# A change to a kernel

A Trainium2 kernel in raw Bass. Each change is traced through the code before it is run; then its result is given, and at the end why.

## The inputs

From the reference program:

~~~python
D_MODEL = 1024
BATCH = 1
SEQ = 512
DEPTH = 1
CHUNK = 64
Q_BLOCK = 128
SB_HEADS = 8
SB_HEAD_DIM = 64
SB_WIDTH = SB_HEADS * SB_HEAD_DIM
SSM_WIDTH = D_MODEL // 2
SSM_GROUP = 16
SSM_GROUPS = SSM_WIDTH // SSM_GROUP
SSM_STATE = 64
DT_MIN = 1e-3
DT_MAX = 1e-1
FFN_HIDDEN = ((8 * D_MODEL // 3 + 255) // 256) * 256
IN_SPLITS = (SB_WIDTH, 2 * SB_WIDTH, 3 * SB_WIDTH, 3 * SB_WIDTH + SSM_WIDTH,
             3 * SB_WIDTH + SSM_WIDTH + D_MODEL)
IN_COLS = 3 * SB_WIDTH + SSM_WIDTH + 2 * D_MODEL
N_MOD = 6
DEEPNORM_ALPHA = (2 * DEPTH) ** 0.25
DEEPNORM_BETA = (8 * DEPTH) ** -0.25
LN_EPS = 1e-5
_first_inputs = first_inputs
_narrow_inputs = first_inputs
DEPTH_2 = 2
GLA_HEADS = 4
GLA_DK = 64
GLA_DV = 128
GLA_GATE_RANK = 16
GLA_GATE_TAU = 16.0
GLA_CHUNK = 64
DSA_HEADS = 8
DSA_HD = 64
IDX_HEADS = 4
IDX_HD = 64
TOPK_MAX = 256
ROPE_THETA = 500000.0
ROPE_FRAC_DIV = 4
SGU_CHUNK = 128
SGU_GROUPS = 8
SGU_WIDTH = D_MODEL
D_FF = 2816
CONV_W = 3
EPS = 1e-6
def setup_inputs(seed=0):
    out = dict(first_inputs(seed))
    for name, value in second_inputs(seed + 1).items():
        if name != "x":
            out[name + "_2"] = value
    for name, value in third_inputs(seed + 2).items():
        if name != "x":
            out[name + "_3"] = value
    return out
def setup_inputs(seed=0):
    import zlib
    import numpy as np
    out = dict(_drawn_inputs(seed))
    spreads = {}
    factors = {'attn_norm_2': 2.774,
     'gla_head_g_2': 5.246,
     'sgu_norm_2': 14.853,
     'ffn_norm_2': 6.357,
     'ffn_conv_b_2': 5.734}
    for name, (base, spread) in spreads.items():
        noise = np.random.default_rng([zlib.crc32(name.encode()), seed]).standard_normal(out[name].shape)
        drawn = base * np.exp(spread * noise) if base else spread * noise
        out[name] = __import__('jax').numpy.asarray(drawn.astype(out[name].dtype))
    for name, factor in factors.items():
        out[name] = (out[name] * factor).astype(out[name].dtype)
    return out
~~~

## The kernel

This version passes the check below. Parts that the changes do not touch are left out, as marked.

~~~python
import math
from contextlib import ExitStack
import numpy as np
import concourse.bass as bass
from concourse import mybir
F32 = mybir.dt.float32
F32R = mybir.dt.float32r
I32 = mybir.dt.int32
ALU = mybir.AluOpType
ACT = mybir.ActivationFunctionType
AXX = mybir.AxisListType.X
P = 128
# ... lines 13 to 15 left out
TT = T // P
# ... lines 17 to 43 left out
    parts, at = [], 0
# ... lines 45 to 84 left out
    def up(self):
        self.total += 1
        return self.handle, 1
    def at(self, k):
        return self.handle, self.base + k
class Gemm:
    def __init__(self, name, n, panels, tiles, kt, evac, ppt=1):
        self.name, self.n, self.panels, self.tiles, self.kt = name, n, panels, tiles, kt
        self.evac, self.ppt = evac, ppt
        self.ppu = len(panels)
def build_program(nc, a, out, debug=None, blocks=(1, 2, 3)):
    ctx = ExitStack()
    with ctx:
# ... lines 98 to 100 left out
        def sig(name):
            if name not in signals:
                signals[name] = Signal(ctx.enter_context(nc.semaphore(name)))
            return signals[name]
# ... lines 105 to 129 left out
        small = place("small", [P, 512])
        ps = ctx.enter_context(nc.psum_tensor("ps", [P, 8, 512], F32))
# ... lines 132 to 135 left out
        def const(name, n=P):
            return cst[:, CONST_AT[name]:CONST_AT[name] + n]
# ... lines 138 to 140 left out
        X = big(0)
        def big_words(i, at, n):
            return arena_t[:, :, :].rearrange("p k t -> p (k t)")[:, 4096 * i + at:4096 * i + at + n]
        def parts(hi, lo, first=0):
            return lambda k: (hi[:, first + k, :], lo[:, first + k, :])
        ACTS = parts(act_hi, act_lo)
        ident = const("ident")
        def kview(w):
            return w.rearrange("(k p) n -> p k n", p=P)
        def slot_view(s, kt, n, of=None):
            return (weights if of is None else of)[:, s, 0:kt * n].rearrange("p (k n) -> p k n", k=kt)
        def cols_panel(w, kt, c0, width):
            def dmas(u, s):
                return [(slot_view(s, kt, width), kview(w)[:, :, bass.ds(c0 + u * width, width)])]
# ... lines 155 to 166 left out
        def feat(name, w, kt, n, evac, c0=0):
            width = 256 if kt == 8 else 512
            tiles = [("w", i * P, P, 0) for i in range(width // P)]
            gemm(name, n, [cols_panel(w, kt, c0, width)], tiles, kt, evac)
        def tok(name, w, kt, n, evac, c0=0):
            gemm(name, n, [cols_panel(w, kt, c0, 256)], [("x", 0, 256, i) for i in range(TT)], kt, evac)
# ... lines 173 to 186 left out
        if 2 in blocks:
# ... lines 188 to 191 left out
            gemm("shared", 1, [lambda u, s: [
                (slot_view(s, KT, 256)[:, :, 64 * i:64 * i + 64], wk[:, :, c0:c0 + 64])
                for i, c0 in enumerate((2064, 2064, 2448, 2448))]],
# ... lines 195 to 231 left out
        for g in order:
            g.base, g.first_panel, g.dmas = dict(running), len(panel_list), len(g.panels[0](0, 0))
            g.marks = len(g.tiles) * g.ppu
            for u in range(g.n):
                for j, dmas in enumerate(g.panels):
# ... lines 237 to 248 left out
        def one_panel(sp, p, p_value, u):
# ... lines 250 to 252 left out
            for dst, src in info["g"].panels[info["j"]](u, info["slot"]):
                sp.dma_start(dst, src).then_inc(panel_in[info["slot"]].handle, 16)
# ... lines 255 to 304 left out
        def split_lo(dve, g, u, j):
            for jj in range(g.ppu):
# ... lines 307 to 311 left out
                nc.vector.tensor_tensor(w_lo[:, s, :], weights[:, s, :], w_hi[:, s, :].bitcast(F32), ALU.subtract)\
# ... lines 313 to 315 left out
        def width_of(g):
            return P if g.kt == HT else 256 if g.kt == KT else 512
        def mm_gemm(pe, name, x, ready=None, beside=None, operand=None):
# ... lines 319 to 333 left out
            def emit(u, j):
                kt = g.kt // g.ppu
                if ready is not None and j == 0 and isinstance(u, int):
                    s = g.first_panel % SLOTS
                    pe.wait_ge(lo_ready.handle, g.first_panel + 1)
                    wh, wl = (slot_view(s, kt, width_of(g), of) for of in (w_hi, w_lo))
                    for k in range(kt):
                        pe.wait_ge(*sig(ready).at(k + 1))
                        xh, xl = x(k)
                        for t, tile in enumerate(g.tiles):
                            o, ops = operands(tile, wh, wl, xh, xl, k, bank_of(g, j, t))
                            for n, (lhs, rhs) in enumerate(ops):
                                last = nc.tensor.matmul(o, lhs, rhs, start=k == 0 and n == 0,
                                                        stop=k == kt - 1 and n == 2)
                            if k == kt - 1:
                                last.then_inc(marks.handle, 1)
                    if beside is not None:
                        for t in range(nt):
                            beside(t)
                    return
                for t, tile in enumerate(g.tiles):
# ... lines 355 to 362 left out
                    for i in range(g.ppu):
# ... lines 364 to 367 left out
                        wh, wl = (slot_view(s, kt, width_of(g), of) for of in (w_hi, w_lo))
                        for k in range(kt):
# ... lines 370 to 373 left out
                            for n, (lhs, rhs) in enumerate(ops):
                                last = nc.tensor.matmul(o, lhs, rhs, start=kk == 0 and n == 0,
                                                        stop=kk == g.kt - 1 and n == 2)
# ... lines 377 to 380 left out
                    if beside is not None:
                        beside(u * nt + t)
# ... lines 383 to 385 left out
            else:
                units(pe, g, emit, loop=beside is None)
        def take(eng, name, signal, tiles, fn, split, extra=None, begun=False, beside=None):
            g = plan[name]
            def emit(u, j):
# ... lines 391 to 394 left out
                for t in range(len(g.tiles)):
# ... lines 396 to 398 left out
                    if beside is not None:
                        beside(u * len(g.tiles) + t)
# ... lines 401 to 403 left out
            else:
                units(eng, g, emit, loop=beside is None)
# ... lines 406 to 409 left out
        def phase(last=None):
# ... lines 411 to 413 left out
            return block
        def stepper(eng, name):
            s = sig(name)
            def step(ins):
                ins.then_inc(*s.up())
                eng.wait_ge(s.handle, s.total)
                return ins
            return step
        def bc(row, n):
            return row.rearrange("p (a t) -> p a t", a=1).broadcast_to([row.shape[0], n, row.shape[1]])
        def bl(c, n):
# ... lines 425 to 430 stand in the diff
                self.src, self.kt, self.center, self.eps, self.n = src, kt, center, eps, kt * P
# ... lines 432 to 443 stand in the diff
                    nc.tensor.matmul(ps[:, 4, :], const("ones"), self.part, start=True, stop=True)\
                      .then_inc(*sig("summed").up())
                for k in range(self.kt):
                    pe.wait_ge(*sig("squared").at(k + 1))
                    last = nc.tensor.matmul(ps[:, 5, :], const("ones"), self.SQ[:, k, :], start=k == 0,
                                            stop=k == self.kt - 1)
                last.then_inc(*sig("squares_summed").up())
# ... lines 451 to 478 stand in the diff
                step(nc.vector.reciprocal(var, var))
            def direct(self):
                return self.split and self.dst is None and self.func == ACT.Identity
            def vector_tiles(self, dve):
                Y = self.dst if self.dst is not None else self.CEN
                cur = self.CEN if self.center else self.src
                def lower(k):
                    dve.wait_ge(*sig("upper_ready").at(k + 1))
                    hi, lo = self.split[0][:, k, :].bitcast(F32), self.split[1][:, k, :]
                    if self.direct() and self.bias:
                        last = nc.vector.scalar_tensor_tensor(lo, self.CEN[:, k, :], self.bias(k), hi, ALU.add, ALU.subtract)
                    else:
                        last = nc.vector.tensor_tensor(lo, Y[:, k, :], hi, ALU.subtract)
# ... lines 492 to 507 stand in the diff
                    for k in range(self.kt):
                        if self.center:
                            act.wait_ge(*sig("centered").at(k + 1))
# ... lines 511 to 518 stand in the diff
                    for k in range(self.kt):
                        act.wait_ge(*sig("normed").at(k + 1))
                        if self.bias:
                            last = nc.scalar.activation(self.split[0][:, k, :], self.CEN[:, k, :], ACT.Identity,
                                                        bias=self.bias(k))
                        else:
                            last = nc.scalar.activation(self.split[0][:, k, :], self.CEN[:, k, :], ACT.Copy)
                        last.then_inc(*sig("upper_ready").up())
                    return
                def upper(k):
                    act.wait_ge(*sig("affine_ready").at(k + 1))
                    nc.scalar.activation(self.split[0][:, k, :], Y[:, k, :], ACT.Copy).then_inc(*sig("upper_ready").up())
                for k in range(self.kt):
                    act.wait_ge(*sig("normed").at(k + 1))
                    nc.scalar.activation(Y[:, k, :], self.CEN[:, k, :], self.func, scale=self.gain(k),
# ... lines 534 to 536 left out
                if self.split:
                    upper(self.kt - 1)
# ... lines 539 to 552 left out
        class Stats:
            def __init__(self, name, center, scratch):
                self.g, self.center, self.tiles = plan[name], center, KT
                self.DEV = [arena_t[:, scratch + i, :] for i in range(2)]
                self.SQ = [arena_t[:, scratch + 2 + i, :] for i in range(2)]
                self.part, self.squares, self.shift = rows[:, 0, :], rows[:, 1, :], rows[:, 4, :]
            def tensor(self, pe, m):
                if self.center and m == 1:
                    pe.wait_ge(sig("tile_dve").handle, self.g.base["tile_dve"] + 1)
                    nc.tensor.matmul(ps[:, 4, :], const("ones"), X[:, 0, :], start=True, stop=True)\
                      .then_inc(*sig("shift_summed").up())
            def vector(self, dve, m):
                for k in [m - 1] + [m] * (m == self.tiles - 1):
                    if k < 0 or not self.center:
                        continue
                    dve.wait_ge(sig("tile_dve").handle, self.g.base["tile_dve"] + k + 1)
                    if k == 0:
                        dve.wait_ge(*sig("shift_summed").at(1))
                        nc.vector.tensor_scalar(self.shift, ps[:, 4, :], 1.0 / P, None, ALU.mult)\
                          .then_inc(*sig("shift_ready").up())
                        dve.wait_ge(*sig("shift_ready").at(1))
                    else:
                        if k > 1:
                            dve.wait_ge(*sig("part_step").at(k - 1))
                        nc.vector.tensor_tensor(self.part, X[:, 0, :] if k == 1 else self.part, X[:, k, :], ALU.add)\
# ... lines 578 to 580 left out
                    nc.vector.tensor_tensor(self.DEV[k % 2], X[:, k, :], self.shift, ALU.subtract)\
                      .then_inc(*sig("deviated").up())
            def scalar(self, act, m):
                for k in [m - 1] + [m] * (m == self.tiles - 1):
                    if k < 0:
                        continue
                    if self.center:
# ... lines 588 to 592 left out
                    nc.scalar.activation(self.SQ[k % 2] if k else self.squares,
                                         self.DEV[k % 2] if self.center else X[:, k, :], ACT.Square)\
                      .then_inc(*sig("tile_squared").up())
            def gpsimd(self, pool):
                pool.wait_ge(*sig("tile_squared").at(1))
                for k in range(1, self.tiles):
# ... lines 599 to 601 left out
                    nc.gpsimd.tensor_tensor(self.squares, self.squares, self.SQ[k % 2], ALU.add)\
                      .then_inc(*sig("square_added").up())
        class Split:
# ... lines 605 to 608 left out
            def scalar_stats(self, act, beside=None):
                self.scalar_beside = beside
            def scalar_tiles(self, act):
                made = 0
                for src, hi, _, make, func in self.tiles:
# ... lines 614 to 616 left out
                    if func:
                        nc.scalar.activation(src, src, func).then_inc(*sig("source_func").up())
                        act.wait_ge(sig("source_func").handle, sig("source_func").total)
                    nc.scalar.activation(hi, src, ACT.Copy).then_inc(*sig("upper_ready").up())
                self.scalar_beside()
            def vector_stats(self, dve, beside=None):
                self.vector_beside = beside
            def vector_tiles(self, dve):
# ... lines 625 to 629 left out
                for k, (src, hi, lo, _, _) in enumerate(self.tiles):
                    source(k + 2)
                    dve.wait_ge(*sig("upper_ready").at(k + 1))
                    nc.vector.tensor_tensor(lo, src, hi.bitcast(F32), ALU.subtract).then_inc(*sig("lower_ready").up())
# ... lines 634 to 636 left out
        def split_tiles(src, hi, lo, make=None, func=None):
            return [(src[:, k, :], hi[:, k, :], lo[:, k, :], make and (lambda k=k: make(k)), func)
                    for k in range(src.shape[1])]
        def start():
            xtok = big(2).rearrange("p k t -> p (k t)").rearrange("p (a n) -> p a n", a=TT)
            stage = big(3).rearrange("p k t -> p (k t)")[:, 0:VTILES * P].rearrange("p (a n) -> p a n", a=VTILES)
            with phase() as block:
                pieces = []
                for name, rows_ in VECTORS:
                    src = a[name]
                    flat = src.rearrange(" ".join("abcd"[:len(src.shape)]) + " -> (" + " ".join("abcd"[:len(src.shape)]) + ")")
                    v = flat.rearrange("(r p) -> r p", p=P)
                    at, left, r0 = COLUMN[name], rows_, 0
                    while left:
                        m = min(left, P - at % P)
                        pieces.append((at // P, at % P, m, v[r0:r0 + m, :]))
# ... lines 653 to 658 stand in the diff
                    sp.dma_start(cst[:, :], a["constants"][:, 0:ncst]).then_inc(sig("loaded").handle, 16)
                    sp.dma_start(xtok, a["x"][0].rearrange("(a p) n -> p a n", p=P)).then_inc(sig("loaded").handle, 16)
                    feed(sp, None)
                    if 1 in blocks:
                        sp.wait_ge(sig("vectors").handle, 16 * len(pieces))
                        for k in range(KT):
                            sp.dma_start(big_words(4, 2048 * k, 2048), a["w_ada"][0, k * P:k * P + P, 0:2048])\
                              .then_inc(sig(f"ada_in{k}").handle, 16)
                @block.scalar
                def _(act):
                    act.wait_ge(*sig("stage_zero").at(1))
                    for tile, p0, m, src in pieces:
                        act.dma_start(stage[p0:p0 + m, tile, :], src).then_inc(sig("vectors").handle, 16)
# ... lines 672 to 674 left out
                def _(pe):
                    pe.wait_ge(sig("loaded").handle, 32)
                    for k in range(KT):
                        for i in range(TT):
                            last = nc.tensor.transpose(ps[:, k % 4, i * P:(i + 1) * P], xtok[:, i, k * P:(k + 1) * P], ident)
# ... lines 680 to 683 left out
                    for i in range(VTILES):
                        last = nc.tensor.transpose(ps[:, 4 + i // 4, (i % 4) * P:(i % 4 + 1) * P], stage[:, i, :], ident)
                    last.then_inc(*sig("turned").up())
                @block.vector
                def _(dve):
# ... lines 689 to 693 left out
                    for i in range(2):
                        nc.vector.memset(small[:, i:i + 1], 0.0).then_inc(sig("hidden_done").handle, 1)
                    dve.wait_ge(hi_ready.handle, 1)
                    nc.vector.tensor_tensor(w_lo[:, 0, :], weights[:, 0, :], w_hi[:, 0, :].bitcast(F32), ALU.subtract)\
                      .then_inc(lo_ready.handle, 1)
        def finish():
            otok = big(2).rearrange("p k t -> p (k t)").rearrange("p (a n) -> p a n", a=TT)
            with phase() as block:
                @block.tensor
                def _(pe):
                    for n in range(8):
# ... lines 705 to 707 left out
                        for k in range(4):
                            last = nc.tensor.transpose(ps[:, n % 4, k * P:(k + 1) * P],
                                                       X[:, half * 4 + k, i * P:(i + 1) * P], ident)
# ... lines 711 to 723 left out
        def products(jobs, extra=None, after=None, norm=None, center=None):
            first = plan[jobs[0][0]]
            stats = Stats(jobs[-1][0], center, 24) if center is not None else None
            def beside(name, what, eng):
                if stats is None or name != jobs[-1][0]:
                    return None
                return lambda m: what(eng, m)
            with phase() as block:
# ... lines 732 to 735 left out
                def _(pe):
                    if norm:
                        norm.tensor(pe)
                    for n, (name, x, _, _) in enumerate(jobs):
                        if norm and n == 1:
                            pe.wait_ge(sig("lower_ready").handle, sig("lower_ready").total)
                        mm_gemm(pe, name, x, "lower_ready" if norm and n == 0 else None,
                                beside(name, stats and stats.tensor, pe))
# ... lines 744 to 746 left out
                def _(act):
# ... lines 748 to 750 left out
                    for n, (name, _, who, fn) in enumerate(jobs):
                        take(act, name, "tile_act", range(len(plan[name].tiles)) if who == "act" else [], fn, split_hi,
                             begun=bool(norm) and n == 0, beside=beside(name, stats and stats.scalar, act))
                @block.vector
                def _(dve):
# ... lines 756 to 758 left out
                    for n, (name, _, who, fn) in enumerate(jobs):
                        take(dve, name, "tile_dve", range(len(plan[name].tiles)) if who == "dve" else [], fn, split_lo,
                             extra and (lambda nm, u: extra(dve, nm, u)), begun=bool(norm) and n == 0,
                             beside=beside(name, stats and stats.vector, dve))
# ... lines 763 to 765 left out
                def _(pool):
                    if after:
                        after("gpsimd", pool, None)
                    if stats:
                        stats.gpsimd(pool)
# ... lines 771 to 786 left out
        def resjob(name, x, gain=None, alpha=1.0):
            nt = len(plan[name].tiles)
            def fn(u, t, bank):
                m = u * nt + t
                xt = at_tile(X, m)
                if gain is None:
                    return nc.vector.scalar_tensor_tensor(xt, xt, alpha, ps[:, bank, :], ALU.mult, ALU.add)
                return nc.vector.scalar_tensor_tensor(xt, ps[:, bank, :], gain(m), xt, ALU.mult, ALU.add)
# ... lines 795 to 799 left out
        def ffn_phase(tag, kind, norm, taps=None, tap_bias=None, gain=None, alpha=1.0, center=True):
            g, go = plan[tag + "_in"], plan[tag + "_out"]
            b = g.base
            rj = resjob(tag + "_out", None, gain, alpha)
            mul = "hidden_mul" if kind == "conv" else "tile_dve"
            mul_rate = {"conv": 1, "swiglu": 1, "convgelu": 2}[kind]
            stats = Stats(tag + "_out", center, 8)
# ... lines 807 to 811 left out
            with phase() as block:
# ... lines 813 to 816 left out
                def _(pe):
                    norm.tensor(pe)
                    mm_gemm(pe, tag + "_in", ACTS, "lower_ready")
                    mm_gemm(pe, tag + "_out", parts(hid_hi, hid_lo), beside=lambda m: stats.tensor(pe, m),
                            operand=lambda k: (sig("hidden_done").handle, b["hidden_done"] + k + 1))
                @block.scalar
                def _(act):
# ... lines 824 to 847 left out
                    take(act, tag + "_out", None, [], None, split_hi, beside=lambda m: stats.scalar(act, m))
                @block.vector
                def _(dve):
                    norm.vector_stats(dve, lambda: split_lo(dve, g, 0, 0))
                    norm.vector_tiles(dve)
                    if gain is not None:
                        scale_residual(dve)
                    def emit(u, j):
# ... lines 856 to 884 left out
                        nc.vector.tensor_tensor(at_tile(hid_lo, u), res, at_tile(hid_hi, u).bitcast(F32), ALU.subtract)\
                          .then_inc(sig("hidden_done").handle, 1)
                    run(dve, emit)
                    take(dve, tag + "_out", "tile_dve", [0], rj[3], split_lo, beside=lambda m: stats.vector(dve, m))
                @block.gpsimd
                def _(pool):
                    stats.gpsimd(pool)
# ... lines 892 to 908 left out
        class FirstNorm(Norm):
# ... lines 910 to 913 left out
            def scalar_stats(self, act, beside=None):
                nc.scalar.activation(small[:, 0:8], cols[:, COLUMN["c"]:COLUMN["c"] + KT], ACT.Silu)\
                  .then_inc(*sig("c_ready").up())
                Norm.scalar_stats(self, act, beside)
            def vector_stats(self, dve, beside=None):
                Norm.vector_stats(self, dve, beside)
# ... lines 920 to 930 left out
        def ada_add(acc, w, k):
            c = small[:, k:k + 1]
# ... lines 933 to 935 left out
        def ada_columns(pe, acc, part):
# ... lines 937 to 976 left out
            def at(k):
                i = part * KT + k
                return mod[:, i:i + 1] if isinstance(i, int) else mod[:, bass.ds(i, 1)]
# ... lines 980 to 1060 left out
                            last = nc.vector.tensor_tensor(d, d, const("before"), ALU.mult)
# ... lines 1062 to 1089 left out
        def block1():
# ... lines 1091 to 1114 left out
            ffn_phase("ffn1", "swiglu", Norm(X, KT, True, LN_EPS, mod_col(4), mod_col(3), split=(act_hi, act_lo)),
                      gain=mod_col(5))
            normalize(X, KT, True, LN_EPS, c1("ln2_g"), c1("ln2_b"), dst=X, stats=True)
        def s5(U, YS):
# ... lines 1119 to 1137 left out
            HS = words(1, 0, 2048).rearrange("p (r j n) -> p r j n", r=2, j=NP)
# ... lines 1139 to 1157 left out
            with phase() as block:
# ... lines 1159 to 1167 left out
                def _(dve):
# ... lines 1169 to 1226 left out
                    def square(dr, di, sr, si):
# ... lines 1228 to 1265 left out
                    hr, hi = HS[:, 0, :, 1:64], HS[:, 1, :, 1:64]
# ... lines 1267 to 1354 left out
                def _(pe):
                    pe.wait_ge(*sig("dt_rows").at(1))
                    nc.tensor.transpose(ps[:, 0, 0:16], ldtw, ident[0:16, 0:16]).then_inc(*sig("dt_turned").up())
# ... lines 1358 to 1408 left out
        def gla(AQ, AK, V, ALR, W2, AR, OUT, select):
# ... lines 1410 to 1423 left out
            with phase() as block:
# ... lines 1425 to 1490 left out
                def _(dve):
# ... lines 1492 to 1501 left out
                    nc.vector.tensor_tensor(ch(DL), ch(B), point(B, 63), ALU.subtract).then_inc(*sig("decays_ready").up())
# ... lines 1503 to 1565 left out
        class SelectKeys:
# ... lines 1567 to 1569 left out
            def __init__(self, IQ, IK, NB, MASK):
# ... lines 1571 to 1576 left out
                self.top, self.cnt = small[:, 0:24], small[:, 24:27]
                self.iw = small[:, 32:48].rearrange("p (i h) -> p i h", i=TT)
            def scores(self):
                IQ, IK, NB3, NS, SC, WK, RL, iw = (self.IQ, self.IK, self.NB3, self.NS, self.SC, self.WK, self.RL,
                                                   self.iw)
                with phase() as block:
# ... lines 1583 to 1603 left out
                    def _(dve):
                        step = stepper(dve, "dve_step")
                        step(nc.vector.tensor_scalar(iw, self.NB[:, :, 64:68], 0.5, None, ALU.mult))
                        nc.vector.tensor_copy(self.MASK[:, 0:P], const("notyet"))
# ... lines 1608 to 1619 left out
                        for b in range(NB3):
                            d = SC[b][:, NS[b] - P:NS[b]]
                            step(nc.vector.tensor_tensor(d, d, const("notyet"), ALU.add))
# ... lines 1623 to 1633 left out
            def beside(self, dve, name, u):
# ... lines 1635 to 1637 left out
            def finish(self, dve, b):
# ... lines 1639 to 1647 left out
                step(nc.vector.tensor_reduce(cnt[:, b:b + 1], gt, AXX, ALU.add))
# ... lines 1649 to 1652 left out
                step(nc.vector.tensor_scalar(m, gt, 1.0, -NEG, ALU.subtract, ALU.mult))
        def sparse_attention(BQ, BK, NB, MASK, OUT):
# ... lines 1655 to 1661 left out
            mx = [small[:, 64 + 4 * i:68 + 4 * i] for i in range(2)]
            nm = [small[:, 72 + 4 * i:76 + 4 * i] for i in range(2)]
            sm = [small[:, 80 + 4 * i:84 + 4 * i] for i in range(2)]
            with phase() as block:
                @block.tensor
                def _(pe):
# ... lines 1668 to 1678 left out
                    def turn(h):
# ... lines 1680 to 1682 left out
                        for j in range(TT):
                            for i in range(j, TT):
                                last = nc.tensor.transpose(TP[:, PACK[j] + P * (i - j):PACK[j] + P * (i - j) + P],
                                                           EX[h % 2][:, MOFF[i] + j * P:MOFF[i] + j * P + P], ident)
# ... lines 1687 to 1742 left out
                def _(dve):
# ... lines 1744 to 1757 left out
                    for h in range(8):
                        dve.wait_ge(*sig("exps_ready").at(h + 1))
                        nc.vector.reciprocal(sm[h % 2], sm[h % 2]).then_inc(*sig("sums_inverted").up())
                        if h < 7:
                            masked(h + 1)
        def sgu(U, V):
# ... lines 1764 to 1766 left out
            st = small[:, 0:48].rearrange("p (i h s) -> p i h s", i=TT, h=2)
            mv = small[:, 48:56].rearrange("p (i s) -> p i s", i=TT)
            sd = small[:, 56:60]
            TMP = [f5[:, 2048:2560], f5[:, 2560:3072]]
            with phase() as block:
# ... lines 1772 to 1779 left out
                def _(pe):
                    pe.wait_ge(sig("sgu_w").handle, 16)
                    for g in range(8):
                        last = nc.tensor.transpose(ps[:, g // 4, P * (g % 4):P * (g % 4) + P], WS[:, g, :], ident)
# ... lines 1784 to 1793 left out
                def _(act):
                    act.wait_ge(*sig("variance").at(1))
                    nc.scalar.activation(sd, sd, ACT.Sqrt).then_inc(*sig("deviation").up())
                @block.vector
                def _(dve):
# ... lines 1799 to 1806 left out
                    nc.vector.tensor_scalar(sd, mv[:, :, 1], LN_EPS, None, ALU.add).then_inc(*sig("variance").up())
                    dve.wait_ge(*sig("w_turned").at(1))
                    nc.vector.tensor_tensor(WT, ps[:, 0:2, :].rearrange("p b (g t) -> p (b g) t", t=P),
                                            bc(const("upto"), 8), ALU.mult)
                    dve.wait_ge(*sig("deviation").at(1))
                    step(nc.vector.reciprocal(sd, sd))
                    for i in range(TT):
                        last = nc.vector.tensor_scalar(V[:, i, :], V[:, i, :], mv[:, i, 0:1], sd[:, i:i + 1],
                                                       ALU.subtract, ALU.mult)
                    step(last)
                    dve.wait_ge(sig("sgu_rows").handle, 48)
                    step(nc.vector.tensor_tensor(V, V, bc(GB, TT), ALU.mult))
                    nc.vector.tensor_tensor(V, V, bc(BB, TT), ALU.add).then_inc(*sig("v_normed").up())
# ... lines 1820 to 1822 left out
                        nc.vector.tensor_tensor(t.rearrange("p (i c) -> p i c", c=P),
                                                ps[:, 4 + g % 4, :].rearrange("p (i c) -> p i c", c=P),
                                                BS[:, g:g + 1, :].broadcast_to([P, TT, P]), ALU.add)\
                          .then_inc(*sig("mixed_out").up())
                        dve.wait_ge(*sig("mixed_out").at(g + 1))
                        nc.vector.tensor_tensor(U[:, g, :], U[:, g, :], t, ALU.mult)
        class HeadNorm:
            def __init__(self, heads, SQ, DIAG):
                self.heads, self.other, self.SQ, self.DIAG = heads, 4 - heads, SQ, DIAG
                self.inv = small[:, 96:112]
            def scalar(self, act):
                for h in range(4):
# ... lines 1835 to 1840 stand in the diff
                for h in range(4):
                    pe.wait_ge(*sig("heads_squared").at(h + 1))
                    for i in range(TT):
                        last = nc.tensor.matmul(ps[:, self.other, 4 * h + i:4 * h + i + 1],
                                                self.SQ[:, h, i * P:i * P + P], const("ones")[:, 0:1],
                                                start=True, stop=True)
                last.then_inc(*sig("heads_summed").up())
                for h in range(4):
                    pe.wait_ge(*sig("diagonals").at(h + 1))
                    nc.tensor.matmul(ps[:, self.other + h, :], const("ones"), self.DIAG[:, h, :], start=True, stop=True)\
                      .then_inc(*sig("inverse_spread").up())
            def vector(self, dve, take_head):
                step = stepper(dve, "dve_step")
                dve.wait_ge(*sig("heads_summed").at(1))
                nc.vector.tensor_scalar(self.inv, ps[:, self.other, 0:16], 1.0 / P, RMS_EPS, ALU.mult, ALU.add)\
                  .then_inc(*sig("variance").up())
                dve.wait_ge(*sig("deviation").at(1))
                step(nc.vector.reciprocal(self.inv, self.inv))
                for h in range(4):
                    nc.vector.tensor_tensor(self.DIAG[:, h, :].rearrange("p (i c) -> p i c", c=P), bc(ident, TT),
                                            bl(self.inv[:, 4 * h:4 * h + 4], P), ALU.mult).then_inc(*sig("diagonals").up())
                for h in range(4):
                    dve.wait_ge(*sig("inverse_spread").at(h + 1))
# ... lines 1864 to 1868 left out
        def block2():
# ... lines 1870 to 1886 left out
            products([fjob("aqk", ACTS, AQK), tjob("av", ACTS, V), fjob("ar", ACTS, AR, ACT.Silu)],
                     select.beside)
            gla(AQK[:, 0:2], AQK[:, 2:4], V, ALR, W2, AR, OA, select)
            sparse_attention(BQ, IQK[:, 2, :], NB, MASK, OB)
            products([resjob("w_o", ACTS)], center=False,
                     norm=Split(split_tiles(OA, act_hi[:, 0:4], act_lo[:, 0:4])
                                + split_tiles(OB, act_hi[:, 4:8], act_lo[:, 4:8])))
            def ffn_layer(tag, l):
                norm = Norm(X, KT, False, RMS_EPS, column("ffn_norm_2", 8 * l), split=(act_hi, act_lo), stats=True)
                ffn_phase(tag, "conv", norm, center=False, taps=conv_taps("ffn_conv_w_2", 132 * l, 44),
# ... lines 1897 to 1899 left out
            products([fjob("sgu_u", ACTS, big(3), GELU), tjob("sgu_v", ACTS, V2, GELU)],
                     norm=Norm(X, KT, False, RMS_EPS, column("sgu_norm_2", 0), split=(act_hi, act_lo), stats=True))
            sgu(big(3), V2)
            products([resjob("sgu_out", ACTS)], center=False, norm=Split(split_tiles(big(3), act_hi, act_lo)))
            ffn_layer("ffn3", 1)
            return Norm(X, KT, False, RMS_EPS, column("final_norm_2", 0), dst=X, split=(act_hi, act_lo), stats=True)
        def hgrn(Q, Fz, V, K):
            lb, om = small[:, 0:8], small[:, 8:16]
            e0, e1, mm = small[:, 16:24], small[:, 24:32], small[:, 32:40]
# ... lines 1909 to 1911 left out
            with phase() as block:
# ... lines 1913 to 1917 left out
                def _(dve):
                    step = stepper(dve, "dve_step")
                    step(nc.vector.tensor_tensor(mm, l0, l1, ALU.max))
                    step(nc.vector.tensor_tensor(e0, l0, mm, ALU.subtract))
                    nc.vector.tensor_tensor(e1, l1, mm, ALU.subtract).then_inc(*sig("logits_ready").up())
                    dve.wait_ge(*sig("logit_exps").at(1))
                    step(nc.vector.tensor_tensor(mm, e0, e1, ALU.add))
                    step(nc.vector.reciprocal(mm, mm))
# ... lines 1926 to 1938 left out
                def _(act):
                    act.wait_ge(*sig("logits_ready").at(1))
                    nc.scalar.activation(small[:, 16:32], small[:, 16:32], ACT.Exp).then_inc(*sig("logit_exps").up())
# ... lines 1942 to 1950 left out
        def hgrn_heads(Q, K, B, V, h0):
# ... lines 1952 to 1954 left out
            dec = small[:, 64:80].rearrange("p (h n) -> p h n", h=4)
# ... lines 1956 to 1966 left out
            with phase() as block:
# ... lines 1968 to 1985 left out
                def _(pool):
                    for lv in range(LEVELS):
# ... lines 1988 to 1994 left out
                        nc.gpsimd.tensor_tensor(d[:, :, 0, :], ref, b[:, :, 0, :], ALU.subtract)
                        nc.gpsimd.tensor_tensor(d[:, :, 1, :], b[:, :, 1, :], ref, ALU.subtract)\
                          .then_inc(*sig("level_diff").up())
                @block.vector
                def _(dve):
                    step = stepper(dve, "dve_step")
                    nc.vector.tensor_tensor(ch(KE), ch(B)[:, :, C - 1:C].broadcast_to([P, 16, C]), ch(B), ALU.subtract)\
# ... lines 2002 to 2022 left out
                    for lv in range(-1, LEVELS):
# ... lines 2024 to 2029 left out
                        mask = const("ident" if lv < 0 else f"level{lv}").bitcast(I32)
                        nc.vector.copy_predicated(att, bc(mask, 16), ps[:, bank:bank + 4, :].rearrange("p h (i c) -> p (h i) c", c=P))\
                          .then_inc(*sig("level_taken").up())
                    def take_head(h, head, inverse):
# ... lines 2034 to 2036 left out
                        nc.vector.tensor_tensor(Q[:, h, :], Q[:, h, :], inverse, ALU.mult)
                    norm.vector(dve, take_head)
                @block.tensor
                def _(pe):
                    pe.wait_ge(*sig("tail_ready").at(1))
                    for h in range(4):
                        for i in range(TT):
                            last = nc.tensor.transpose(ps[:, h, i * P:i * P + P], KE[:, h, i * P:i * P + P], ident)
# ... lines 2045 to 2076 left out
        def block3(norm):
# ... lines 2078 to 2111 left out
            products([resjob("out3", ACTS, alpha=ALPHA)], center=True, norm=Split(split_tiles(big(5), act_hi, act_lo)))
            norm = Norm(X, KT, True, LN_EPS, column("ln1_g_3", 0), column("ln1_b_3", 0), dst=X, split=(act_hi, act_lo),
                        stats=True)
            ffn_phase("ffn4", "convgelu", norm, taps=conv_taps("w_ffn_dw_3", 0, 22), tap_bias=column("b_ffn_dw_3", 0),
                      alpha=ALPHA)
            normalize(X, KT, True, LN_EPS, column("ln2_g_3", 0), column("ln2_b_3", 0), dst=X, stats=True)
# ... lines 2118 to 2162 left out
~~~

## The check

Each version is built for the chip and then run in the instruction-level simulator with its race detector on. The run must end, and the outputs must be finite and agree with the reference within bounds. A version can fail by a data race, a semaphore race, a deadlock, NaN or inf, wrong values, a read of memory that it has not written, or a refusal by the build. The simulator fills memory that was never written with NaN and refuses most reads of bytes that still belong to an earlier tile.

## Change 1, to the kernel above

~~~diff
--- before.py
+++ after.py
@@ -425,6 +425,8 @@
             return c.rearrange("p (a b) -> p a b", b=1).broadcast_to([c.shape[0], c.shape[1], n])
         def small_row(i):
             return rows[:, i, :]
+        def load_sqrt():
+            nc.scalar.activation(small[:, 461:462], small[:, 460:461], ACT.Sqrt)
         class Norm:
             def __init__(self, src, kt, center, eps, gain, bias=None, func=ACT.Identity, dst=None, split=None,
                          cen=24, sq=32, stats=False):
@@ -432,12 +434,23 @@
                 self.gain, self.bias, self.func, self.dst, self.split, self.stats = gain, bias, func, dst, split, stats
                 self.CEN, self.SQ = arena_t[:, cen:cen + kt, :], arena_t[:, sq:sq + kt, :]
                 self.part, self.squares, self.mean, self.var, self.shift = (rows[:, i, :] for i in range(5))
+                self.after_tiles = None
+                self.by_token, self.square, self.diag = small[:, 448:452], small[:, 452:456], self.var
+                self.inverse = ps[:, 5, :] if stats else self.var
             def tensor(self, pe):
                 if self.stats:
+                    rows_ = (self.squares, self.part, self.shift) if self.center else (self.squares,)
+                    for n, row in enumerate(rows_):
+                        for i in range(TT):
+                            last = nc.tensor.matmul(ps[:, 6, 4 * n + i:4 * n + i + 1], row[:, i * P:i * P + P],
+                                                    const("ones")[:, 0:1], start=True, stop=True)
+                    last.then_inc(*sig("squares_summed").up())
                     if self.center:
-                        nc.tensor.matmul(ps[:, 4, :], const("ones"), self.part, start=True, stop=True)
-                    nc.tensor.matmul(ps[:, 5, :], const("ones"), self.squares, start=True, stop=True)\
-                      .then_inc(*sig("squares_summed").up())
+                        nc.tensor.matmul(ps[:, 4, :], const("ones"), self.part, start=True, stop=True)\
+                          .then_inc(*sig("summed").up())
+                    pe.wait_ge(*sig("diagonals").at(1))
+                    nc.tensor.matmul(self.inverse, const("ones"), self.diag, start=True, stop=True)\
+                      .then_inc(*sig("inverse_spread").up())
                     return
                 if self.center:
                     pe.wait_ge(*sig("part_sum").at(1))
@@ -451,28 +464,45 @@
             def vector_stats(self, dve, beside=None):
                 step = stepper(dve, "norm_step")
                 n, mean, var = self.n, self.mean, self.var
-                def centre():
-                    for k in range(self.kt):
+                def centre(lo, hi):
+                    for k in range(lo, hi):
                         nc.vector.tensor_tensor(self.CEN[:, k, :], self.src[:, k, :], mean, ALU.subtract)\
                           .then_inc(*sig("centered").up())
-                if self.stats and self.center:
+                if self.stats:
+                    v, d = self.by_token, self.square
                     dve.wait_ge(*sig("squares_summed").at(1))
-                    step(nc.vector.scalar_tensor_tensor(mean, ps[:, 4, :], 1.0 / n, self.shift, ALU.mult, ALU.subtract))
-                    step(nc.vector.tensor_tensor(var, mean, mean, ALU.mult))
-                    step(nc.vector.scalar_tensor_tensor(var, ps[:, 5, :], 1.0 / n, var, ALU.mult, ALU.subtract))
-                    nc.vector.tensor_scalar(var, var, 0.0, self.eps, ALU.max, ALU.add).then_inc(*sig("variance").up())
-                    step(nc.vector.tensor_tensor(mean, mean, self.shift, ALU.add))
-                    centre()
-                else:
                     if self.center:
-                        nc.vector.tensor_reduce(self.part, self.src.rearrange("p k t -> p t k"), AXX, ALU.add)\
-                          .then_inc(*sig("part_sum").up())
+                        step(nc.vector.tensor_scalar(d, ps[:, 6, 8:12], 1.0 / P, None, ALU.mult))
+                        step(nc.vector.scalar_tensor_tensor(d, ps[:, 6, 4:8], 1.0 / n, d, ALU.mult, ALU.subtract))
+                        step(nc.vector.tensor_tensor(d, d, d, ALU.mult))
+                        step(nc.vector.scalar_tensor_tensor(v, ps[:, 6, 0:4], 1.0 / n, d, ALU.mult, ALU.subtract))
+                        nc.vector.tensor_scalar(v, v, 0.0, self.eps, ALU.max, ALU.add).then_inc(*sig("variance").up())
+                    else:
+                        nc.vector.tensor_scalar(v, ps[:, 6, 0:4], 1.0 / n, self.eps, ALU.mult, ALU.add)\
+                          .then_inc(*sig("variance").up())
+                    if self.center:
                         dve.wait_ge(*sig("summed").at(1))
                         step(nc.vector.tensor_scalar(mean, ps[:, 4, :], 1.0 / n, None, ALU.mult))
-                        centre()
-                    dve.wait_ge(*sig("squares_summed").at(1))
-                    nc.vector.tensor_scalar(var, ps[:, 5, :], 1.0 / n, self.eps, ALU.mult, ALU.add)\
-                      .then_inc(*sig("variance").up())
+                        centre(0, 2)
+                    dve.wait_ge(*sig("deviation").at(1))
+                    step(nc.vector.reciprocal(v, v))
+                    nc.vector.tensor_tensor(self.diag.rearrange("p (i c) -> p i c", c=P), bc(ident, TT), bl(v, P),
+                                            ALU.mult).then_inc(*sig("diagonals").up())
+                    if self.center:
+                        centre(2, self.kt)
+                        dve.wait_ge(*sig("centered").at(self.kt))
+                    self.after_tiles = beside
+                    dve.wait_ge(*sig("inverse_spread").at(1))
+                    return
+                if self.center:
+                    nc.vector.tensor_reduce(self.part, self.src.rearrange("p k t -> p t k"), AXX, ALU.add)\
+                      .then_inc(*sig("part_sum").up())
+                    dve.wait_ge(*sig("summed").at(1))
+                    step(nc.vector.tensor_scalar(mean, ps[:, 4, :], 1.0 / n, None, ALU.mult))
+                    centre(0, self.kt)
+                dve.wait_ge(*sig("squares_summed").at(1))
+                nc.vector.tensor_scalar(var, ps[:, 5, :], 1.0 / n, self.eps, ALU.mult, ALU.add)\
+                  .then_inc(*sig("variance").up())
                 if beside:
                     beside()
                 dve.wait_ge(*sig("deviation").at(1))
@@ -492,16 +522,18 @@
                     last.then_inc(*sig("lower_ready").up())
                 for k in range(self.kt):
                     if self.direct():
-                        last = nc.vector.scalar_tensor_tensor(self.CEN[:, k, :], cur[:, k, :], self.gain(k), self.var,
+                        last = nc.vector.scalar_tensor_tensor(self.CEN[:, k, :], cur[:, k, :], self.gain(k), self.inverse,
                                                               ALU.mult, ALU.mult)
                     else:
-                        last = nc.vector.tensor_tensor(self.CEN[:, k, :], cur[:, k, :], self.var, ALU.mult)
+                        last = nc.vector.tensor_tensor(self.CEN[:, k, :], cur[:, k, :], self.inverse, ALU.mult)
                     last.then_inc(*sig("normed").up())
                     if self.split and k >= 2:
                         lower(k - 2)
                 if self.split:
                     lower(self.kt - 2)
                     lower(self.kt - 1)
+                if self.after_tiles:
+                    self.after_tiles()
             def scalar_stats(self, act, beside=None):
                 if not self.stats:
                     cur = self.CEN if self.center else self.src
@@ -511,8 +543,10 @@
                         nc.scalar.activation(self.SQ[:, k, :], cur[:, k, :], ACT.Square).then_inc(*sig("squared").up())
                 if beside:
                     beside()
+                load_sqrt()
+                v = self.by_token if self.stats else self.var
                 act.wait_ge(*sig("variance").at(1))
-                nc.scalar.activation(self.var, self.var, ACT.Sqrt).then_inc(*sig("deviation").up())
+                nc.scalar.activation(v, v, ACT.Sqrt).then_inc(*sig("deviation").up())
             def scalar_tiles(self, act):
                 Y = self.dst if self.dst is not None else self.CEN
                 if self.direct():
@@ -653,6 +687,7 @@
                         at, left, r0 = at + m, left - m, r0 + m
                 @block.gpsimd
                 def _(pool):
+                    nc.gpsimd.memset(small[:, 460:461], 1.0)
                     nc.gpsimd.memset(stage, 0.0).then_inc(*sig("stage_zero").up())
                 @block.sync
                 def _(sp):
@@ -1835,6 +1870,7 @@
                     act.wait_ge(*sig("heads_ready").at(h + 1))
                     nc.scalar.activation(self.SQ[:, h, :], ps[:, self.heads + h, :], ACT.Square)\
                       .then_inc(*sig("heads_squared").up())
+                load_sqrt()
                 act.wait_ge(*sig("variance").at(1))
                 nc.scalar.activation(self.inv, self.inv, ACT.Sqrt).then_inc(*sig("deviation").up())
             def tensor(self, pe):
~~~

### Trace

1. Hunks in order.
- `load_sqrt()` is new: ACT reads `small[:, 460:461]` and writes `small[:, 461:462]`.
- `Norm.__init__` adds `after_tiles`, `by_token` (small 448:452), `square` (small 452:456), `diag` (row 3, the old `var`) and `inverse` (PSUM bank 5 with stats, else `var`).
- `tensor` with stats: 4 or 12 one-column matmuls into bank 6, a mean matmul into bank 4 signalled by `summed`, a wait on `diagonals`, and a spread matmul into bank 5 signalled by `inverse_spread`.
- `vector_stats`: a separate stats path on [P,4] operands, `centre(lo, hi)` in two parts, and `beside` deferred.
- `vector_tiles`: `self.var` becomes `self.inverse`, and `after_tiles` runs last.
- `scalar_stats`: `load_sqrt`, then Sqrt of `v`.
- `start`: a Pool memset of small 460. `HeadNorm.scalar`: `load_sqrt`.

2. Shapes in bank 6. `row[:, i * P:i * P + P]` is K=128, M=128; `const("ones")[:, 0:1]` is N=1. The output is [128, 1] at column 4n+i: squares in 0:4, part in 4:8, shift in 8:12. `HeadNorm.tensor` has the same orientation. Does `start=True` on each column spoil its neighbours? The Trainium skill's PSUM page says it clears bits, not data, over the zero region; every one of these groups is a single matmul, so the eleven other columns keep their values.

3. Arithmetic with center, n=1024. `shift` is ps4/P, equal on all 128 partitions, so its column sum is 128·shift and `1.0 / P` restores shift. Next, d = part/n − shift = mean − shift. Then d is squared, and v = squares/n − d². The squares are of X − shift, so this is the variance. It is clamped at 0 and eps is added. Without center, v = squares/n + eps. Both agree with the removed formulas. The mean row used to be (mean − shift) + shift; now it is ps4/n, the same quantity.

4. Spread. `diag` viewed (i c) receives ident[p,c]·v[p,i]. `bl(v, P)` is [128,4,128] and `bc(ident, TT)` is [128,4,128]. Multiplying by ones gives out[q, 128i+c] = v[c,i], which is token 128i+c. That is the layout of `row[:, i*P+c]`, so no token is permuted.

5. Handshakes, center case. PE: 12 matmuls, increment `squares_summed` to 1, matmul bank 4, `summed` 1, wait `diagonals` 1. DVE: wait `squares_summed` 1, four steps, `variance` 1, wait `summed` 1, mean step, `centre(0, 2)` raising `centered` to 2, wait `deviation` 1. ACT: `beside`, `load_sqrt`, wait `variance` 1, `deviation` 1. DVE: reciprocal step, `diagonals` 1, `centre(2, 8)`, wait `centered` 8, wait `inverse_spread` 1. PE is freed by `diagonals`, which precedes the DVE wait on `inverse_spread`. No cycle appears. Without center, `summed` and `centered` are neither raised nor awaited.

6. Same-engine reads on DVE. The Vector page warns that the DRAIN does not protect a read after write. Each d or v result goes through `step` or is handed to ACT. v is read by DVE again only after `deviation`. `mean` is stepped before `centre`. CEN[0..7] is covered by `centered` at 8, and `diag` is read only by PE after `diagonals`. No unguarded pair remains in the stats path. In the non-stats path, `squares_summed` follows `squared`, and the ACT squares wait on each `centered`, so CEN is complete there.

7. Operand legality. At most one tensor input may come from PSUM on VectorE. `scalar_tensor_tensor(d, ps[:, 6, 4:8], ..., d, ...)` has one; `scalar_tensor_tensor(self.CEN, cur, gain, self.inverse)` has one, since `cur` is SBUF; the plain `tensor_tensor` has one. `self.inverse` is one bank, 512 fp32. GpSimd touches only SBUF `small`.

8. Does DVE's long read of bank 5 meet a PE write? Formerly banks 4 and 5 were finished with before the first tile. Now normed(0) to normed(7) read bank 5 while PE starts on the first panel once `lower_ready` reaches 1. In the ready path k=0 writes `bank_of(g, j, t)` while DVE is reading for k=3 and up. The printed tile lists give 2 tiles for `width = 256` and TT=4 for `tok`. `bank_of` itself is left out. The call takes g, j and t, with j=0 here. The residual gemm runs beside `Stats.tensor`, which writes bank 4, so at least there the gemm stays off that bank. Two to four tiles starting at bank 0 would occupy 0..3, but the start bank is unprinted.

9. Later units. The first unit's k=7 waits for `lower_ready` 8. `lower(7)` waits for `upper_ready` 8. For direct norms ACT raises that after `normed` 8; for others it follows the affine step, which also waits on `normed`. So DVE's last bank 5 read is complete before j=1, u=1 or a second job, and any use of bank 5 there is ordered. A norm without split has no gemm behind it in the printed code.

10. Deferred `beside`. `split_lo(dve, g, 0, 0)` now runs after `lower(7)`. PE waits `lo_ready` at `first_panel + 1` before any k. DVE's bank 5 reads have completed when `split_lo` runs, because `lower(7)` waited on `upper_ready` 8. Step 8's doubt about the start bank stays. Can DVE stall before `after_tiles`? It waits only on `upper_ready`, raised by ACT from `normed`, and ACT never waits on PE there. `take(... begun=True)` still skips the already started panel, so the `lo_ready` count is unchanged. `self.after_tiles = None` covers non-stats norms, where `beside` stays in place.

11. Who writes small 460? Pool's memset precedes the `stage` memset in `start`, the first phase; every load_sqrt is in a later phase. The memset has no increment of its own; the phase end, whose lines are left out, orders it before the later phases; `sgu` ends with an unsignalled multiply into U that the next phase reads, so phases must order such work. Printed users of `small` reach column 111. Users in omitted lines cannot be checked.

12. Signals. `summed`, `diagonals`, `inverse_spread`, `variance` and `deviation` all exist already. The HeadNorm phases contain no Norm, so each `at(1)` has one incrementer. FirstNorm is built without printed stats, so its `inverse` is `var`; its constructor is left out. Rows 0, 1 and 4 hold the Stats results across the phase boundary; the old center path already read all three.

13. Weighing: no fault is established. The riskiest access is the prolonged bank 5 read beside the gemm. That the gemm stays off bank 5 rests on the left-out `bank_of`. What else remains is an unseen use of small 448..461 or an unseen reader of `norm.var`. The forecast is a pass.

Verdict before the run: it passes the check (chance of passing: 85 in 100).

### Result

The version passed the check.

## Why change 1 passed

A near version failed with a data race:

~~~text
RaceCondition: Single-core race (core 0)
READ(arena_49) without proper synchronization with prior op WRITE(arena_49) which is DVE instruction #534, but this READ is only synchronized with DVE instructions through #533.
Prior Instruction I-3997 : DVE TensorTensor wait:S[norm_step]>=8 out=[dt.float32@arena_49_set+12288:[[34816, 128], [1, 512]]] in=[dt.float32@arena_49_set:[[34816, 128], [1, 512]], dt.float32@rows_61_set+1024:[[2560, 128], [1, 512]]] op=AluOpType.subtract  update:S[centered]++1
[cut]
~~~

From that version to this one:

~~~diff
--- before.py
+++ after.py
@@ -465,6 +465,6 @@
                 step = stepper(dve, "norm_step")
                 n, mean, var = self.n, self.mean, self.var
-                def centre():
-                    for k in range(self.kt):
+                def centre(lo, hi):
+                    for k in range(lo, hi):
                         nc.vector.tensor_tensor(self.CEN[:, k, :], self.src[:, k, :], mean, ALU.subtract)\
                           .then_inc(*sig("centered").up())
@@ -481,4 +481,8 @@
                         nc.vector.tensor_scalar(v, ps[:, 6, 0:4], 1.0 / n, self.eps, ALU.mult, ALU.add)\
                           .then_inc(*sig("variance").up())
+                    if self.center:
+                        dve.wait_ge(*sig("summed").at(1))
+                        step(nc.vector.tensor_scalar(mean, ps[:, 4, :], 1.0 / n, None, ALU.mult))
+                        centre(0, 2)
                     dve.wait_ge(*sig("deviation").at(1))
                     step(nc.vector.reciprocal(v, v))
@@ -486,7 +490,6 @@
                                             ALU.mult).then_inc(*sig("diagonals").up())
                     if self.center:
-                        dve.wait_ge(*sig("summed").at(1))
-                        step(nc.vector.tensor_scalar(mean, ps[:, 4, :], 1.0 / n, None, ALU.mult))
-                        centre()
+                        centre(2, self.kt)
+                        dve.wait_ge(*sig("centered").at(self.kt))
                     self.after_tiles = beside
                     dve.wait_ge(*sig("inverse_spread").at(1))
@@ -497,5 +500,5 @@
                     dve.wait_ge(*sig("summed").at(1))
                     step(nc.vector.tensor_scalar(mean, ps[:, 4, :], 1.0 / n, None, ALU.mult))
-                    centre()
+                    centre(0, self.kt)
                 dve.wait_ge(*sig("squares_summed").at(1))
                 nc.vector.tensor_scalar(var, ps[:, 5, :], 1.0 / n, self.eps, ALU.mult, ALU.add)\
~~~

The easiest place to break is DVE reading `self.CEN` right after writing it. The first multiply in `vector_tiles` reads `cur[:, k, :]`, which is CEN when `center` is set. The Vector skill page says DRAIN does not make a same-engine read after write safe, so a completion wait is needed.

In the kernel before change 1, `step(nc.vector.reciprocal(var, var))` stood after `centre()`, and its semaphore wait covered the subtractions. Change 1 moves the stats reciprocal ahead of the last subtractions. Only `dve.wait_ge(*sig("centered").at(self.kt))`, after `centre(2, self.kt)`, now guards them. Tiles 0 and 1 are covered by it too.

The near version ran `centre()` after both the reciprocal and the diagonal multiply, then waited only for `inverse_spread`. PE raises that after `diagonals`, which precedes the subtractions, so it proves nothing about them.

Its message fits. The prior write subtracts into `arena_49_set+12288`, which is 24·512 and hence CEN tile 0. It waits `norm_step>=8`, the mean step just before it, and updates `centered`. It is DVE #534, while the reader is synchronised only through #533. The reader is not named; likely it is the first normalising multiply. The deciding rule comes from the message and the skill page.

The trace in hindsight. The forecast was right. Step 6 decided it: "CEN[0..7] is covered by `centered` at 8", with step 5 placing that wait before `inverse_spread`. Step 13 ranked the bank 5 read as riskiest and did not name the CEN wait, but step 6 had closed it. Step 8's doubt stayed open.

Step 8 rested on the left-out `bank_of`. Step 10 partly rested on left-out ACT and `take` lines, step 11 on the left-out phase end and unseen users of `small`, and step 12 on the left-out FirstNorm constructor. The pass settles those doubts for the simulator only; a chip was not run.

To carry over. When a same-engine step with a wait is moved ahead of writes it used to follow, check that the first reader of those writes still has a completion wait covering the last of them. A handshake with another engine counts only if its signal was raised after those writes.
